# A change to a kernel

A Trainium2 kernel in raw Bass. Each change is traced through the code before it is run; then its result is given, and at the end why.

## The inputs

From the reference program:

~~~python
D_MODEL = 1024
BATCH = 1
SEQ = 512
DEPTH = 1
MIX_WIDTH = D_MODEL
ATTN_WIDTH = D_MODEL // 2
HGRN_WIDTH = MIX_WIDTH - ATTN_WIDTH
DIFF_HEADS = 4
DIFF_VDIM = ATTN_WIDTH // DIFF_HEADS
DIFF_QK = DIFF_VDIM // 2
Q_BLOCK = 128
HGRN_HEADS = 4
HGRN_DIM = HGRN_WIDTH // HGRN_HEADS
HGRN_CHUNK = 64
PEER_HEADS = 8
N_KEYS = 128
N_EXPERTS = N_KEYS * N_KEYS
PEER_TOPK = 16
PEER_QDIM = 256
PEER_QHALF = PEER_QDIM // 2
PEER_TOKEN_BLOCK = 128
N_MOD = 6
EPS = 1e-6
SPLIT_SIZES = [DIFF_HEADS * 2 * DIFF_QK, DIFF_HEADS * 2 * DIFF_QK, ATTN_WIDTH,
               HGRN_WIDTH, HGRN_WIDTH, HGRN_WIDTH, HGRN_WIDTH]
IN_COLS = sum(SPLIT_SIZES)
SPLIT_POINTS = [int(v) for v in np.cumsum(SPLIT_SIZES)[:-1]]
kernel_name = "hybrid_diffattn_hgrn2_peer_block"
_drawn_inputs = setup_inputs
def setup_inputs(seed: int = 0) -> dict:
    key = jax.random.key(seed)
    ks = jax.random.split(key, 20)
    f32 = jnp.float32
    D = D_MODEL
    nrm = lambda k, shp, s: jax.random.normal(k, shp, f32) * s
    gain = lambda k, shp: 1.0 + 0.02 * jax.random.normal(k, shp, f32)
    return {
        "x": nrm(ks[0], (BATCH, SEQ, D), 1.0),
        "c": nrm(ks[1], (BATCH, D), 1.0),
        "w_ada": nrm(ks[2], (DEPTH, D, N_MOD * D), 0.5 * D ** -0.5),
        "b_ada": nrm(ks[3], (DEPTH, N_MOD * D), 0.02),
        "g_pre_mix": gain(ks[4], (DEPTH, D)),
        "g_post_mix": gain(ks[5], (DEPTH, D)),
        "g_pre_ffn": gain(ks[6], (DEPTH, D)),
        "g_post_ffn": gain(ks[7], (DEPTH, D)),
        "w_in": nrm(ks[8], (DEPTH, D, IN_COLS), D ** -0.5),
        "lam_qk": nrm(ks[9], (DEPTH, 4, DIFF_QK), 0.1),
        "g_diff_sub": gain(ks[10], (DEPTH, DIFF_VDIM)),
        "lb_theta": nrm(ks[11], (DEPTH + 1, HGRN_WIDTH), 0.1),
        "g_hgrn_out": gain(ks[12], (DEPTH, HGRN_DIM)),
        "w_out": nrm(ks[13], (DEPTH, MIX_WIDTH, D), MIX_WIDTH ** -0.5),
        "w_pq": nrm(ks[14], (DEPTH, D, PEER_HEADS * PEER_QDIM), D ** -0.5),
        "sub_keys": nrm(ks[15], (DEPTH, PEER_HEADS, 2, N_KEYS, PEER_QHALF), PEER_QHALF ** -0.5),
        "expert_u": nrm(ks[16], (DEPTH, N_EXPERTS, D), D ** -0.5),
        "expert_v": nrm(ks[17], (DEPTH, N_EXPERTS, D), D ** -0.5),
    }
def setup_inputs(seed=0):
    import zlib
    import numpy as np
    out = dict(_drawn_inputs(seed))
    spreads = {}
    factors = {'g_post_ffn': 8.0, 'lam_qk': 3.484, 'lb_theta': 4.566, 'g_hgrn_out': 3.08}
    for name, (base, spread) in spreads.items():
        noise = np.random.default_rng([zlib.crc32(name.encode()), seed]).standard_normal(out[name].shape)
        drawn = base * np.exp(spread * noise) if base else spread * noise
        out[name] = __import__('jax').numpy.asarray(drawn.astype(out[name].dtype))
    for name, factor in factors.items():
        out[name] = (out[name] * factor).astype(out[name].dtype)
    return out
~~~

## The kernel

This version passes the check below. Parts that the changes do not touch are left out, as marked.

~~~python
from contextlib import ExitStack
import concourse.bass as bass
from concourse import mybir
F32 = mybir.dt.float32
F32R = mybir.dt.float32r
BF16 = mybir.dt.bfloat16
U32 = mybir.dt.uint32
ALU = mybir.AluOpType
ACT = mybir.ActivationFunctionType
AX_X = mybir.AxisListType.X
P = 128
D = 1024
S = 512
TT = S // P
KC = D // P
# ... lines 16 to 19 left out
PH = 8
TOPK = 16
NKEY = 128
# ... lines 23 to 27 left out
RAW = 4
SPLIT = (2, 4)
UNIT = 1024
JG = 4
GROUPS = NKEY // JG
TB = 32
DT = TT - 1
LONE = TT - DT
SD = DT * P
SO = LONE * P
NTB = SD // TB
SLOTS = PH * TOPK
FETCH = DT + RAW - 1
CHUNK_K = 16
KEPT = 28
# ... lines 43 to 45 left out
        self.sem = sem
# ... lines 47 to 51 left out
class LoopSteps:
    def __init__(self, sem, i, each):
        self.sem, self.i, self.each = sem, i, each
# ... lines 55 to 59 left out
    def done(self):
        assert self.n == self.each, self.n
class Memory:
    pass
def build(nc, a):
    with ExitStack() as outer:
        m = Memory()
        def sb(name, shape, dt=F32, stack=outer):
            return stack.enter_context(nc.sbuf_tensor(name, shape, dt))
        def sem(name):
            return outer.enter_context(nc.semaphore(name))
        m.sb, m.sem = sb, sem
# ... lines 72 to 85 left out
        m.rowg = sb("rowg", [P, 2, D])
# ... lines 87 to 89 left out
        m.gsub = sb("sub_gains", [P, 2])
        m.unit_landed = [sem(f"unit_landed{i}") for i in range(RAW)]
        m.unit_hi = sem("unit_hi")
        m.unit_lo = sem("unit_lo")
        m.unit_used = sem("unit_used")
        m.unit_evac = sem("unit_evac")
        m.units = 0
        m.evacs = 0
        stage_project(nc, a, m)
        stage_mix(nc, a, m)
        m.actT = sb("actT", [P, 2, KC, S], F32R)
        m.split = SPLIT[1]
# ... lines 102 to 108 stand in the diff
        m.iota_bf = m.room[:, at + NKEY:at + NKEY + NKEY * ROUND // 2].bitcast(BF16).rearrange("p (k t) -> p k t", t=ROUND)
        m.iota_end = at + NKEY + NKEY * ROUND // 2
        m.raw = m.sb("raw3", [P, RAW, UNIT])
        m.hl = m.sb("hl3", [P, 2, SPLIT[1], UNIT], F32R)
        stage_join(nc, a, m)
        stage_select(nc, a, m)
        m.v_raw = m.sb("v_raw", [P, JG, D])
        m.v_landed = [sem(f"v_landed{j}") for j in range(JG)]
        m.stored = [sem("stored0"), sem("stored1")]
        stage_gates(nc, a, m)
        m.gates_landed = [sem("gates_landed0"), sem("gates_landed1")]
        m.gates_in = m.sb("group_gates", [P, 2, NTB, JG, TB])
        m.acts_in = m.sb("acts_in", [P, JG, SD])
        m.kept = m.sb("kept_acts", [P, KEPT, S])
        stage_rest(nc, a, m)
        stage_experts(nc, a, m)
def units_load(nc, sp, m, src, raw, n0, count, after=None, done=0):
# ... lines 126 to 140 left out
def units_hi(nc, act, m, raw, hl, n0, count, done=0):
    def body(i, k, first):
        for u in range(done if first else 0, RAW):
# ... lines 144 to 146 left out
            nc.scalar.activation(hl[:, 0, u % m.split, :], raw[:, u, :], ACT.Copy).then_inc(m.unit_hi, 1)
# ... lines 148 to 151 left out
def unit_lo(nc, dve, m, raw, hl, u, n):
    dve.wait_ge(m.unit_hi, n + 1)
    nc.vector.tensor_tensor(hl[:, 1, u % m.split, :], raw[:, u, :], hl[:, 0, u % m.split, :].bitcast(F32),
                            ALU.subtract).then_inc(m.unit_lo, 1)
PASSES = ((0, 0), (0, 1), (1, 0))
def column_units_pe(nc, pe, m, hl, n0, e0, count, piece_lo=None):
# ... lines 158 to 199 left out
def row_units_dve(nc, dve, m, raw, hl, dst, n0, e0, groups, after=None, done=0, evac=None,
                  between=None):
# ... lines 202 to 271 left out
def split_act(nc, act, m, actT, banks, piece, transposed, bank_free, piece_lo, hi_ready, modulated, sh, between=None,
              turned=None):
    for dc in range(KC):
# ... lines 275 to 283 left out
        nc.scalar.activation(actT[:, 0, dc, :], piece[:, dc % 2, :], ACT.Copy).then_inc(hi_ready, 1)
def modulate(nc, m, out, x, modulated, sh, dc):
    if not modulated:
        return nc.scalar.activation(out, x, ACT.Copy)
    return nc.scalar.activation(out, x, ACT.Identity, scale=m.scale[:, dc:dc + 1], bias=m.mod[:, sh + dc:sh + dc + 1])
def split_dve(nc, dve, actT, piece, hi_ready, piece_lo, between=None):
    for dc in range(KC):
# ... lines 291 to 293 left out
        nc.vector.tensor_tensor(actT[:, 1, dc, :], piece[:, dc % 2, :], actT[:, 0, dc, :].bitcast(F32),
                                ALU.subtract).then_inc(piece_lo, 1)
def stage_project(nc, a, m):
# ... lines 297 to 311 left out
    with ExitStack() as own:
# ... lines 313 to 323 left out
        spare = m.projT[:, KC * S:]
# ... lines 325 to 342 left out
        def _(sp):
# ... lines 344 to 363 left out
            pair(PAIRS_FIRST[1], spare, m.ada_landed[3])
# ... lines 365 to 415 left out
        def _(act):
# ... lines 417 to 421 left out
            for t in range(TT):
                nc.scalar.activation(xn[:, t, :], x[:, t, :], ACT.Copy, scale=m.rstd[:, t:t + 1]).then_inc(xn_ready, 1)
            for dc in range(KC):
                act.wait_ge(transposed, dc + 1)
                nc.scalar.activation(xT[:, dc, :], m.psum[dc % 2][:], ACT.Copy).then_inc(bank_free, 1)
            for u in range(2):
                act.wait_ge(m.unit_landed[u], 16)
                nc.scalar.activation(hl[:, 0, u, :], raw[:, u, :], ACT.Copy).then_inc(m.unit_hi, 1)
            act.wait_ge(bank_free, KC)
            act.wait_ge(scale_ready, 1)
            for dc in range(KC):
# ... lines 433 to 437 left out
                nc.scalar.activation(m.actT[:, 0, dc, :], xT[:, dc, :], ACT.Copy).then_inc(hi_ready, 1)
# ... lines 439 to 453 left out
        def _(dve):
# ... lines 455 to 460 left out
            ada_dve(nc, dve, m, acc, spare, 1)
# ... lines 462 to 476 left out
            for dc in range(KC):
                dve.wait_ge(hi_ready, dc + 1)
                nc.vector.tensor_tensor(m.actT[:, 1, dc, :], xT[:, dc, :], m.actT[:, 0, dc, :].bitcast(F32),
                                        ALU.subtract).then_inc(piece_lo, 1)
# ... lines 481 to 493 left out
            nc.vector.tensor_tensor(theta[:, 0:HEADS], theta[:, 0:HEADS], theta[:, HEADS:2 * HEADS],
                                    ALU.subtract).then_inc(theta_diff, 1)
# ... lines 496 to 558 left out
def stage_mix(nc, a, m):
    with ExitStack() as own:
        def sb(name, shape, dt=F32):
            return m.sb(name, shape, dt, own)
# ... lines 563 to 622 left out
        def _(act):
# ... lines 624 to 626 left out
            for n in range(STEPS_A + LAST):
# ... lines 628 to 636 left out
                if n >= 3:
                    h, t = divmod(n - 3, TT)
                    act.wait_ge(attn_out, n - 2)
                    A(cat[:, t, h * HD:(h + 1) * HD], m.psum[5][:, 0:HD], ACT.Copy).then_inc(attn_read, 1)
                if 2 <= n < STEPS_A + 2:
# ... lines 642 to 645 left out
                    A(mixedT[:, n % 2, 0:k], m.psum[4][:, 0:k], ACT.Copy).then_inc(mixedT_ready, 1)
# ... lines 647 to 666 left out
                for i in KB_AT.get(n, ()):
                    act.wait_ge(kb_tr, i + 1)
                    A(kbT[:, i, :], m.psum[6 + i % 2][:], ACT.Copy).then_inc(kbT_ready, 1)
# ... lines 670 to 675 left out
            def scale_out(t):
                act.wait_ge(inverses, t + 1)
                for h in range(HEADS):
                    last = A(cat[:, t, (HEADS + h) * HD:(HEADS + h + 1) * HD], m.psum[t][:, h * HD:(h + 1) * HD],
                             ACT.Copy, scale=ss[:, 1, t, h:h + 1])
# ... lines 681 to 694 left out
        def _(dve):
# ... lines 696 to 702 left out
            m.dve.then(dve, V.tensor_tensor(lams[:, 0:1], lams[:, 3:4], lams[:, 2:3], ALU.subtract))
# ... lines 704 to 745 left out
            for n in range(STEPS_A + LAST):
# ... lines 747 to 771 left out
                if item is not None:
                    if item == 0:
# ... lines 774 to 776 left out
                        V.tensor_tensor(e, bv, ref, ALU.subtract).then_inc(diff_ready, 1)
                    elif item == "kb":
                        dve.wait_ge(f_ready, 2 * len(LEVELS))
                        e = E[:, 1, :].rearrange("p (n c) -> p n c", c=CHUNK)
                        V.tensor_tensor(e, last_b.to_broadcast([P, HEADS * NCH, CHUNK]), b_k, ALU.subtract
                                        ).then_inc(diff_ready, 1)
                    else:
# ... lines 784 to 788 left out
                        V.tensor_tensor(e, bv, ref, ALU.subtract).then_inc(diff_ready, 1)
# ... lines 790 to 913 left out
def stage_join(nc, a, m):
    h2T = m.actT
    with ExitStack() as own:
# ... lines 917 to 925 left out
        sem = m.sem
# ... lines 927 to 963 left out
        def _(act):
            A = nc.scalar.activation
            rounds = n0 // RAW
            def hi(n):
# ... lines 968 to 970 left out
                A(hl[:, 0, n % RAW, :], raw[:, n % RAW, :], ACT.Copy).then_inc(m.unit_hi, 1)
# ... lines 972 to 979 left out
            for dc in range(KC):
                act.wait_ge(cat_tr, dc + 1)
                A(catT[:, 0, dc, :], m.psum[dc % 4][:], ACT.Copy, scale=m.gsub[:, dc // HEADS:dc // HEADS + 1]
# ... lines 983 to 1003 left out
            for dc in range(KC):
# ... lines 1005 to 1012 left out
                A(h2T[:, 0, dc, :], piece[:, dc % 4, :], ACT.Copy).then_inc(hi_ready, 1)
# ... lines 1014 to 1016 left out
        def _(dve):
# ... lines 1018 to 1020 left out
            def times_gain(g, t):
                dve.wait_ge(squared, g * TT + t + 1)
                V.tensor_tensor(y[:, t, g * S:(g + 1) * S], m.psum[4 + t][:], m.rowg[:, 0, g * S:(g + 1) * S], ALU.mult
                                ).then_inc(m.unit_evac, 1)
            for dc in range(KC):
                dve.wait_ge(cat_hi, dc + 1)
                V.scalar_tensor_tensor(catT[:, 1, dc, :], m.psum[dc % 4][:], m.gsub[:, dc // HEADS:dc // HEADS + 1],
                                       catT[:, 0, dc, :].bitcast(F32), ALU.mult, ALU.subtract).then_inc(cat_lo, 1)
# ... lines 1029 to 1032 left out
            for c in range(4):
                dve.wait_ge(row_ready, c + 1)
                m.dve.then(dve, V.tensor_copy(m.rowg[:, c // 2, (c % 2) * S:(c % 2 + 1) * S], m.psum[c][:]))
# ... lines 1036 to 1066 left out
            for dc in range(KC):
                dve.wait_ge(hi_ready, dc + 1)
                V.tensor_tensor(h2T[:, 1, dc, :], piece[:, dc % 4, :], h2T[:, 0, dc, :].bitcast(F32), ALU.subtract
# ... lines 1070 to 1139 left out
PRE = GROUPS
# ... lines 1141 to 1153 left out
def stage_select(nc, a, m):
    with ExitStack() as own:
        def sb(name, shape, dt=F32):
            return m.sb(name, shape, dt, own)
        qT = sb("qT", [P, RAW, S])
        keys = sb("keys", [P, HJ * NKEY])
        raw, hl = m.raw, m.hl
        scores = sb("key_scores", [P, HJ, TT * NKEY])
        early = qT[:, 0:2, :]
        rest = sb("rest", [P, 2 * TT, NKEY])
# ... lines 1164 to 1173 left out
        n = 3 * DT * SLOTS
        slots = room[:, 0:n].rearrange("p (t w n) -> p t w n", t=DT, w=3)
        slots_u = room[:, n:n + 3 * TT * SLOTS].bitcast(U32).rearrange("p (w t n) -> p w t n", t=TT, w=3)
        chosen = room[:, TT * D - TT * SLOTS:].rearrange("p (t h k) -> p t h k", t=TT, h=PH)
        n = m.iota_end
        places = room[:, n:n + NCAND]
        token = room[:, n + NCAND:n + NCAND + LONE]
        n += NCAND + LONE
        total = room[:, n:n + TT * PH].rearrange("p (t h) -> p t h", t=TT)
        sem = m.sem
# ... lines 1184 to 1195 left out
        def _(sp):
            sp.dma_start(keys[:], a.keys).then_inc(keys_landed, 16)
            units_load(nc, sp, m, a.w_pq, raw, n0, HJ, done=RAW)
            def body(i, first):
                for u in range(RAW):
# ... lines 1201 to 1203 left out
                    if not (first and u < 2):
                        sp.wait_ge(m.unit_evac, i + (e0 + HJ + u - 1))
                        sp.dma_start(a.early[bass.ds(i + (u - 2), 1), :, :].rearrange("a p f -> p (a f)"),
                                     early[:, u % 2, :]).then_inc(early_stored[u % 2], 16)
# ... lines 1208 to 1213 left out
            for u in range(2):
                sp.wait_ge(m.unit_evac, e0 + HJ + early_units - 1 + u)
                sp.dma_start(a.early[early_units - 2 + u], early[:, u, :]).then_inc(early_stored[u], 16)
        @block.gpsimd
        def _(pool):
            g = nc.gpsimd
            for out, pattern, step in ((places, [[1, NCAND]], 0), (m.iota, [[1, NKEY]], 0),
                                       (m.iota_bf, [[1, NKEY], [0, ROUND]], 0), (token, [[P, LONE]], 1)):
                g.iota(out, pattern, base=SD if step else 0, channel_multiplier=step,
                       allow_small_or_imprecise_dtypes=True).then_inc(iota_ready, 1)
            def codes(k, b):
                pool.wait_ge(index_ready, k)
                g.tensor_copy(vf[:, b, 0], vi[:, b, 0:TT, :]).then_inc(places_ready, 1)
                g.tensor_scalar(vf[:, b, 1], vi[:, b, TT:, :], float(NKEY), None, ALU.mult).then_inc(places_ready, 1)
# ... lines 1228 to 1231 left out
            def low(n):
                u = n % RAW
                pool.wait_ge(m.unit_hi, n0 + n + 1)
                g.tensor_tensor(hl[:, 1, u, :], raw[:, u, :], hl[:, 0, u, :].bitcast(F32),
                                ALU.subtract).then_inc(m.unit_lo, 1)
# ... lines 1237 to 1242 left out
        def _(act):
            def hi(i, k, u):
                act.wait_ge(m.unit_landed[u], k * 16 + (n0 // RAW + 1) * 16)
                act.wait_ge(m.unit_used, i + (n0 - m.split + 1 + u))
                nc.scalar.activation(hl[:, 0, u % m.split, :], raw[:, u, :], ACT.Copy).then_inc(m.unit_hi, 1)
            def read_queries(i, u):
                act.wait_ge(m.unit_used, i + (n0 + u + 1))
                nc.scalar.activation(qT[:, u % RAW, :], m.psum[u % 2][:], ACT.Copy).then_inc(m.unit_evac, 1)
            def read_scores(i, u):
                act.wait_ge(scored, i + (u + 1))
                nc.scalar.activation(scores[:, bass.ds(i + u, 1), :].rearrange("p a n -> p (a n)"),
                                     m.psum[2 + u % RAW][:], ACT.Copy).then_inc(scores_read, 1)
# ... lines 1255 to 1265 left out
            def early_round(i, k, first):
                for u in range(RAW):
# ... lines 1268 to 1270 left out
                    elif not first or u >= 1:
# ... lines 1272 to 1274 left out
                        nc.scalar.activation(early[:, (u - 1) % 2, :], m.psum[(u - 1) % 2][:], ACT.Gelu
# ... lines 1276 to 1286 left out
            for t in range(DT):
                act.wait_ge(slots_tr, t + 1)
                nc.scalar.activation(m.slotsT[:, :, t * P:(t + 1) * P],
                                     m.psum[4 + t][:, 0:3 * P].rearrange("p (w n) -> p w n", w=3), ACT.Copy
# ... lines 1291 to 1293 left out
            nc.scalar.activation(early[:, 1, :], m.psum[1][:], ACT.Gelu).then_inc(m.unit_evac, 1)
            act.wait_ge(slots_read, DT)
        @block.vector
        def _(dve):
# ... lines 1298 to 1343 left out
            V.tensor_tensor(tops, tops, total.rearrange("p t h -> p (t h)").unsqueeze(2)
                            .to_broadcast([P, TT * PH, TOPK]), ALU.subtract).then_inc(shifted, 1)
# ... lines 1346 to 1348 left out
            for t in range(TT):
                to = slots[:, t, 2, :] if t < DT else m.own_gate[:, t - DT, :]
# ... lines 1351 to 1356 left out
            st.then(dve, V.tensor_scalar(slots_u[:, 0], slots_u[:, 2], NKEY - 1, None, ALU.bitwise_and))
# ... lines 1358 to 1360 left out
            for b in range(LONE):
# ... lines 1362 to 1364 left out
        def _(pe):
# ... lines 1366 to 1375 left out
            def score(i, u, first):
# ... lines 1377 to 1381 left out
                for t in range(TT):
                    last = nc.tensor.matmul(m.psum[2 + u % RAW][:, t * P:(t + 1) * P],
                                            qT[:, u % RAW, t * P:(t + 1) * P],
                                            keys[:, bass.ds((i + u) * NKEY, NKEY)], start=True, stop=True)
# ... lines 1386 to 1410 left out
    m.evacs += HJ + early_units
ROUND = 8
ACT_ROWS = 4
PER = 4
CHUNKS = ROUND // PER
GATE_PAIRS = SD // (2 * TB)
BUFS = 2
DROW = NKEY * SD + 1024
def stage_gates(nc, a, m):
    with ExitStack() as own:
        def sb(name, shape, dt=F32):
# ... lines 1422 to 1433 stand in the diff
        gated = sem("gated")
        gates_read = [sem("gates_read_by_act"), sem("gates_read_by_dve")]
        acts_stored = m.acts_stored = [sem(f"acts_stored{i}") for i in range(RAW)]
        stored = m.stored
        n0, e0 = m.units, m.evacs
        rounds = SD // ROUND
        count = rounds
        per_half = TB // ROUND
        pool_n = ROUND - ACT_ROWS
        block = own.enter_context(nc.Block())
        def chunk_bank(b, c):
            return m.psum[2 + CHUNKS * (b % BUFS) + c]
        @block.sync
        def _(sp):
            def store_acts(n):
                sp.wait_ge(m.unit_evac, e0 + n + 1)
                sp.dma_start(a.early[EARLY + n], acts[:, n % RAW, :]).then_inc(acts_stored[n % RAW], 16)
            def store_gates(q):
# ... lines 1452 to 1454 left out
                dst = a.gates[:, 0:NKEY * SD].rearrange("p (g n) -> p g n", n=NTB * JG * TB)
                sp.dma_start(dst[:, 0:GROUPS, q * JG * TB:(q + 1) * JG * TB],
                             gates[:, k, :, :].rearrange("p (g j) t -> p g (j t)", j=JG)).then_inc(stored[k], 16)
# ... lines 1458 to 1465 left out
        def _(pool):
            def body(i, first):
                for b in range(per_half):
                    pool.wait_ge(hits_ready, i * per_half + (b + 1))
                    if not (first and b < BUFS):
                        pool.wait_ge(gated, i * (per_half * CHUNKS) + (b + 1 - BUFS) * CHUNKS)
                    n = bass.ds(i * TB + b * ROUND, pool_n)
                    nc.gpsimd.tensor_tensor(
                        onehot1[:, b % BUFS, 0:pool_n, :].rearrange("p t k -> p k t"), hits[:, b % BUFS, :, 0:pool_n],
                        slotsT[:, 2, n].unsqueeze(1).to_broadcast([P, NKEY, pool_n]), ALU.mult
# ... lines 1476 to 1480 left out
        def _(act):
            A = nc.scalar.activation
            def hi(n):
                act.wait_ge(m.unit_landed[n % RAW], (n0 // RAW + n // RAW + 1) * 16)
                act.wait_ge(m.unit_used, n0 - m.split + 1 + n)
                A(hl[:, 0, n % m.split, :], raw[:, n % RAW, :], ACT.Copy).then_inc(m.unit_hi, 1)
            def gelu(n):
                act.wait_ge(m.unit_used, n0 + n + 1)
                if n >= RAW:
                    act.wait_ge(acts_stored[n % RAW], 16 * (n // RAW))
                A(acts[:, n % RAW, :], m.psum[n % 2][:], ACT.Gelu).then_inc(m.unit_evac, 1)
            def scale_rows(r):
                act.wait_ge(hits_ready, r + 1)
                if r >= BUFS:
                    act.wait_ge(gated, (r + 1 - BUFS) * CHUNKS)
                for u in range(pool_n, ROUND):
                    at = r * ROUND + u
                    last = A(onehot1[:, r % BUFS, u, :], hits[:, r % BUFS, :, u], ACT.Copy,
                             scale=slotsT[:, 2, at:at + 1])
                last.then_inc(act_rows, 1)
            def read_gates(r):
# ... lines 1502 to 1505 left out
                at = r % per_half * ROUND
                A(gates[:, k, :, at:at + PER], chunk_bank(r, 0)[:].rearrange("p (t j) -> p j t", t=PER), ACT.Copy
# ... lines 1508 to 1517 left out
        def _(dve):
            V = nc.vector
            m.dve.then(dve, V.tensor_copy(first_bf[:], slotsT[:, 0, :]))
            def low(n):
                dve.wait_ge(m.unit_hi, n0 + n + 1)
                V.tensor_tensor(hl[:, 1, n % m.split, :], raw[:, n % RAW, :], hl[:, 0, n % m.split, :].bitcast(F32),
                                ALU.subtract).then_inc(m.unit_lo, 1)
            def onehots(r):
                if r >= BUFS:
                    dve.wait_ge(gated, (r + 1 - BUFS) * CHUNKS)
                n = slice(r * ROUND, (r + 1) * ROUND)
                V.tensor_tensor(hits[:, r % BUFS], iota_bf,
                                first_bf[:, n].unsqueeze(1).to_broadcast([P, NKEY, ROUND]), ALU.is_equal
                                ).then_inc(hits_ready, 1)
                V.tensor_tensor(onehot2[:, r % BUFS], iota.unsqueeze(1).to_broadcast([P, ROUND, NKEY]),
                                slotsT[:, 1, n].unsqueeze(2).to_broadcast([P, ROUND, NKEY]), ALU.is_equal
                                ).then_inc(second_ready, 1)
            def read_second_half(r):
# ... lines 1536 to 1539 left out
                at = r % per_half * ROUND + PER
                V.tensor_copy(gates[:, k, :, at:at + PER], chunk_bank(r, 1)[:].rearrange("p (t j) -> p j t", t=PER)
# ... lines 1542 to 1549 left out
        def _(pe):
# ... lines 1551 to 1560 left out
            def round_(i, b, first):
                pe.wait_ge(pool_rows, i * per_half + (b + 1))
                pe.wait_ge(second_ready, i * per_half + (b + 1))
                for c in range(CHUNKS):
                    if not (first and b < BUFS):
                        pe.wait_ge(gates_read[c], i * per_half + (b - BUFS + 1))
                    if c == pool_n // PER:
                        pe.wait_ge(act_rows, i * per_half + (b + 1))
                    for k in range(PER):
                        u = c * PER + k
                        last = nc.tensor.matmul(chunk_bank(b, c)[:, k * NKEY:(k + 1) * NKEY],
                                                onehot1[:, b % BUFS, u, :], onehot2[:, b % BUFS, u, :],
                                                start=True, stop=True)
                    last.then_inc(gated, 1)
            def body(i, first):
                for n in range(per_half):
                    tile(i, n, first)
                    round_(i, n, first)
            body(0, True)
            with pe.Fori(1, rounds // per_half) as i:
                body(i, False)
            tile(count // per_half, 0, False)
# ... lines 1583 to 1588 stand in the diff
        sem = m.sem
        acts_stored, stored_before = m.acts_stored, SD // ROUND // RAW
        gates_landed = m.gates_landed
# ... lines 1592 to 1603 stand in the diff
        def _(sp):
            size = NTB * JG * TB
            def load_gates(g):
                if g >= 2:
                    sp.wait_ge(weighed, (g - 1) * JG)
                at = (first_group + g) * size
                sp.dma_start(gates[:, g % 2].rearrange("p b j t -> p (b j t)"), a.gates[:, at:at + size]
                             ).then_inc(gates_landed[g % 2], 16)
            def store(n):
                sp.wait_ge(weighed, n + 1)
                sp.dma_start(a.early[WEIGHED_FROM + n], kept[:, n % KEPT, :]).then_inc(acts_stored[n % RAW], 16)
            for k in range(2):
                sp.wait_ge(m.stored[k], 16 * GATE_PAIRS)
            for u in range(RAW):
                sp.wait_ge(acts_stored[u], 16 * stored_before)
            load_gates(0)
# ... lines 1620 to 1634 stand in the diff
            def hi(n):
                act.wait_ge(m.unit_landed[n % RAW], (n0 // RAW + n // RAW + 1) * 16)
                act.wait_ge(m.unit_used, n0 - m.split + 1 + n)
# ... lines 1638 to 1648 stand in the diff
            def hi_of_v(n):
                act.wait_ge(m.v_landed[n], 16)
                act.wait_ge(m.unit_used, n0 + count - RAW + n + 1)
                A(hl[:, 0, n, :], m.v_raw[:, n, :], ACT.Copy).then_inc(m.v_hi, 1)
            for n in range(count):
                if n + 2 < count:
# ... lines 1655 to 1665 stand in the diff
            def low(n):
                dve.wait_ge(m.unit_hi, n0 + n + 1)
                V.tensor_tensor(hl[:, 1, n % m.split, :], raw[:, n % RAW, :], hl[:, 0, n % m.split, :].bitcast(F32),
                                ALU.subtract).then_inc(m.unit_lo, 1)
            def weigh(n):
                g, j = divmod(n, JG)
                if j == 0:
                    dve.wait_ge(gates_landed[g % 2], (g // 2 + 1) * 16)
                dve.wait_ge(m.unit_evac, e0 + n + 1)
                part = kept[:, n % KEPT, 0:SD].rearrange("p (b t) -> p b t", t=TB)
                V.tensor_tensor(part, part, gates[:, g % 2, :, j, :], ALU.mult).then_inc(weighed, 1)
            def lo_of_v(n):
                dve.wait_ge(m.v_hi, n + 1)
                V.tensor_tensor(hl[:, 1, n, :], m.v_raw[:, n, :], hl[:, 0, n, :].bitcast(F32), ALU.subtract
                                ).then_inc(m.v_lo, 1)
# ... lines 1681 to 1693 stand in the diff
                for u in range(1 if first else 0, RAW):
                    pe.wait_ge(m.unit_lo, i + (n0 + 1 + u))
                    if not (first and u < 2):
                        pe.wait_ge(m.unit_evac, i + (e0 - 1 + u))
                    for kc in range(KC):
                        for j, (x, z) in enumerate(PASSES):
                            last = nc.tensor.matmul(m.psum[u % 2][:], hl[:, x, u % m.split, kc * P:(kc + 1) * P],
                                                    m.actT[:, z, kc, :], start=(kc == 0 and j == 0),
                                                    stop=(kc == KC - 1 and j == 2))
                    last.then_inc(m.unit_used, 1)
# ... lines 1704 to 1710 stand in the diff
    return m.psum[2 + half * DT + t]
def expert_tile(nc, pe, m, w, i, j, first, final, bank_done=None):
    pe.wait_ge(m.v_lo, i + (j + 1))
    pe.wait_ge(m.w_ready, i + (j + 1))
    places = [(t, half) for half in range(2) for t in range(DT)]
    if final:
        places.sort()
    for t, half in places:
        for k, (x, z) in enumerate(PASSES):
            last = nc.tensor.matmul(bank(m, t, half)[:], w[:, x, t * P:(t + 1) * P],
                                    m.hl[:, z, j, half * S:(half + 1) * S],
                                    start=(first and k == 0), stop=(final and k == 2))
        if final:
            last.then_inc(bank_done, 1)
    if not final:
        last.then_inc(m.v_used, 1)
def group_order():
    kinds = (("plain", 0, WEIGHED_FROM // JG), ("stored", WEIGHED_FROM // JG, (NKEY - KEPT) // JG),
             ("kept", (NKEY - KEPT) // JG, GROUPS))
    places = [((g - lo + 0.5 - 0.4 * (kind == "kept")) / (hi - lo), g, kind)
              for kind, lo, hi in kinds for g in range(lo, hi)]
    return [(g, kind) for _, g, kind in sorted(places)]
SEQUENCE = group_order()
TILES = [g * JG + j for g, _ in SEQUENCE for j in range(JG)]
def stage_experts(nc, a, m):
    with ExitStack() as own:
        def sb(name, shape, dt=F32):
            return m.sb(name, shape, dt, own)
        v_raw, v, gates, acts, kept = m.v_raw, m.hl, m.gates_in, m.acts_in, m.kept
        free = m.actT[:].rearrange("p a k s -> p (a k s)")
        w = free[:, 0:2 * JG * SD].rearrange("p (a j t) -> p a j t", a=2, j=JG)
# ... lines 1742 to 1756 stand in the diff
        fetch_landed = [sem(f"fetch_landed{i}") for i in range(FETCH)]
        act_landed = [sem("own_act_landed0"), sem("own_act_landed1")]
        fetch_read, own_weighed, own_added = sem("fetch_read"), sem("own_weighed"), sem("own_added")
        squares, roots, out_ready = sem("squares5"), sem("roots5"), sem("out_ready")
        part_ready, bank_done = sem("part_ready5"), sem("bank_done5")
        parts = sb("sumsq_parts5", [P, 2, TT])
        first_part = sb("first_part5", [P, TT])
        x2_landed, out_stored = sem("x2_landed"), sem("out_stored")
        tiles = NKEY
        chunks = SLOTS // CHUNK_K
        first_row = 8
        kinds = [kind for _, kind in SEQUENCE]
        plain_at = [n for n in range(NKEY) if kinds[n // JG] == "plain"]
        block = own.enter_context(nc.Block())
        def kind(n):
            return kinds[n // JG]
        def plain_before(n):
            return sum(JG for k in kinds[:n // JG] if k == "plain") + (n % JG if kind(n) == "plain" else 0)
        def loads_before(n):
            return sum(k != "kept" for k in kinds[:n // JG])
        def source(n):
            if kind(n) == "plain":
                return weighed[:, plain_before(n) % 3, :]
            if kind(n) == "stored":
                return acts[:, n % JG, :]
            return kept[:, (TILES[n] - WEIGHED_FROM) % KEPT, 0:SD]
        @block.sync
        def _(sp):
            size = NTB * JG * TB
            last_load = [None]
            def load_v(n):
                j = n % JG
                sp.wait_ge(v_lo, n - JG + 1)
                sp.dma_start(v_raw[:, j, :], a.v[TILES[n]]).then_inc(v_landed[j], 16)
            def load_acts(n):
                j = n % JG
                earlier = [i for i in range(n // JG) if kinds[i] != "kept"]
                if earlier:
                    sp.wait_ge(w_ready, earlier[-1] * JG + j + 1)
                if kind(n) == "stored":
                    r = TILES[n] - WEIGHED_FROM
                    sp.wait_ge(acts_stored[r % RAW], 16 * (stored_before + r // RAW + 1))
                sp.dma_start(acts[:, j, :], a.early[TILES[n], :, 0:SD]).then_inc(acts_landed[j], 16)
            def load_gates(s):
                q = plain_before(s * JG) // JG
                if q >= 2:
                    sp.wait_ge(weighed_done, (q - 1) * JG)
                at = SEQUENCE[s][0] * size
                sp.dma_start(gates[:, q % 2].rearrange("p b j t -> p (b j t)"), a.gates[:, at:at + size]
                             ).then_inc(gates_landed[q % 2], 16)
            for s in range(GROUPS + 1):
# ... lines 1808 to 1816 stand in the diff
                sp.dma_start(v_raw[:, t, :], a.x2[:, t, :]).then_inc(x2_landed, 16)
            for i, t in enumerate(LAST_TILES):
                sp.wait_ge(out_ready, i + 1)
                sp.dma_start(a.out[t * P:(t + 1) * P, :], v_raw[:, t, :]).then_inc(out_stored, 16)
            sp.wait_ge(out_stored, 16 * TT)
        @block.gpsimd
        def _(pool):
            rows_of_v = a.v.rearrange("j p d -> (j p) d")
            acts_of_u = a.early.rearrange("n p (t o) -> (n p t) o", o=1)
            def fetch_row(k):
                if k >= FETCH:
                    pool.wait_ge(fetch_read, k - FETCH + 1)
# ... lines 1829 to 1832 left out
            def fetch_act(k):
                nc.gpsimd.indirect_dma_start(
                    out=own_act[:, k:k + 1], out_offset=None, in_=acts_of_u,
# ... lines 1836 to 1839 left out
            for u in range(RAW):
                pool.wait_ge(acts_stored[u], 16 * (stored_before + (NKEY - WEIGHED_FROM) // RAW))
            for k in range(CHUNK_K):
                fetch_act(k)
            for c in range(chunks):
                if 1 <= c < chunks - 1:
                    pool.wait_ge(own_weighed, c)
                for k in range(c * CHUNK_K, (c + 1) * CHUNK_K):
                    if c < chunks - 1:
                        fetch_act(k + CHUNK_K)
                    if k + FETCH < SLOTS:
                        fetch_row(k + FETCH)
        @block.scalar
        def _(act):
            A = nc.scalar.activation
            def hi_of_w(n):
                if kind(n) == "plain":
                    act.wait_ge(weighed_done, plain_before(n) + 1)
                elif kind(n) == "stored":
                    act.wait_ge(acts_landed[n % JG], (loads_before(n) + 1) * 16)
                if n >= JG:
                    act.wait_ge(v_used, n - JG + 1)
                A(w[:, 0, n % JG, :], source(n), ACT.Copy).then_inc(w_hi, 1)
            def hi_of_v(n):
                j = n % JG
                act.wait_ge(v_landed[j], (n // JG + 1) * 16)
                if n >= JG:
# ... lines 1867 to 1875 stand in the diff
                    if t < DT:
                        act.wait_ge(bank_done, 2 * t + half + 1)
                        x = bank(m, t, half)[:]
                    else:
                        act.wait_ge(own_added, 1)
                        x = y[:, t, half * S:(half + 1) * S]
                    A(square[:, half, :], x, ACT.Square, accum_out=parts[:, half, t:t + 1]).then_inc(squares, 1)
                    act.wait_ge(squares, 2 * i + half + 1)
                act.wait_ge(part_ready, i + 1)
                A(m.rstd[:, t:t + 1], parts[:, 1, t:t + 1], ACT.Sqrt, bias=first_part[:, t:t + 1], scale=1.0 / D
                  ).then_inc(roots, 1)
        @block.vector
        def _(dve):
            V = nc.vector
            def weigh(n):
                if kind(n) != "plain":
                    return
                j, i = n % JG, plain_before(n)
                q = i // JG
                if j == 0:
                    dve.wait_ge(gates_landed[q % 2], ((rest_groups + 1 - q % 2) // 2 + q // 2 + 1) * 16)
                dve.wait_ge(acts_landed[j], (loads_before(n) + 1) * 16)
                if i >= 3:
                    dve.wait_ge(w_ready, plain_at[i - 3] + 1)
                V.tensor_tensor(weighed[:, i % 3, :].rearrange("p (b t) -> p b t", t=TB),
                                acts[:, j, :].rearrange("p (b t) -> p b t", t=TB), gates[:, q % 2, :, j, :],
                                ALU.mult).then_inc(weighed_done, 1)
            def lo_of_v(n):
                j = n % JG
                dve.wait_ge(v_hi, n + 1)
                V.tensor_tensor(v[:, 1, j, :], v_raw[:, j, :], v[:, 0, j, :].bitcast(F32), ALU.subtract
                                ).then_inc(v_lo, 1)
            def lo_of_w(n):
                dve.wait_ge(w_hi, n + 1)
                V.tensor_tensor(w[:, 1, n % JG, :], source(n), w[:, 0, n % JG, :].bitcast(F32), ALU.subtract
                                ).then_inc(w_ready, 1)
            def weigh_own(c):
                dve.wait_ge(act_landed[c % 2], 16 * CHUNK_K * (c // 2 + 1))
                ks = slice(c * CHUNK_K, (c + 1) * CHUNK_K)
                V.tensor_tensor(w3[:, ks], own_act[:, ks], m.own_gate[:, 0, ks], ALU.mult).then_inc(own_weighed, 1)
                dve.wait_ge(own_weighed, c + 1)
            def add_row(k):
                dve.wait_ge(fetch_landed[k % FETCH], 16 * (k // FETCH + 1))
                total = own_sum[k % 2]
                if k < 2:
                    ins = V.tensor_scalar(total, fetched[k % FETCH], w3[:, k:k + 1], None, ALU.mult)
                else:
                    dve.wait_ge(fetch_read, k - 1)
                    ins = V.scalar_tensor_tensor(total, fetched[k % FETCH], w3[:, k:k + 1], total, ALU.mult, ALU.add)
                ins.then_inc(fetch_read, 1)
            def own_rows(n):
                steps = tiles - first_row
                i = n - first_row
                if i >= 0:
                    for k in range(i * SLOTS // steps, (i + 1) * SLOTS // steps):
                        if k % CHUNK_K == 0:
# ... lines 1932 to 1941 stand in the diff
            V.tensor_tensor(y[:, DT, :], own_sum[0], own_sum[1], ALU.add).then_inc(own_added, 1)
            dve.wait_ge(x2_landed, 16 * TT)
            dve.wait_ge(own_added, 1)
            for i, t in enumerate(LAST_TILES):
                for half in range(2):
                    part = y[:, t, half * S:(half + 1) * S]
                    dve.wait_ge(squares, 2 * i + half + 1)
                    if half == 0:
                        V.tensor_scalar(first_part[:, t:t + 1], parts[:, 0, t:t + 1], 1.0 / D, EPS, ALU.mult, ALU.add
                                        ).then_inc(part_ready, 1)
                    x = bank(m, t, half)[:] if t < DT else part
                    m.dve.then(dve, V.tensor_tensor(part, x, m.rowg[:, 1, half * S:(half + 1) * S], ALU.mult))
                dve.wait_ge(roots, i + 1)
                m.dve.then(dve, V.reciprocal(m.rstd[:, t:t + 1], m.rstd[:, t:t + 1]))
                V.scalar_tensor_tensor(v_raw[:, t, :], y[:, t, :], m.rstd[:, t:t + 1], v_raw[:, t, :], ALU.mult,
                                       ALU.add).then_inc(out_ready, 1)
# ... lines 1958 to 1964 stand in the diff
            for j in range(JG):
                expert_tile(nc, pe, m, w[:, :, j, :], NKEY - JG, j, False, j == JG - 1, bank_done)
def kernel(**inputs):
    import numpy as np
    import concourse.bacc as bacc
    from concourse.bass_utils import run_bass_kernel_spmd
    def get(name):
        return np.asarray(inputs[name])
    def columns(w):
        n = w.shape[1] // P
        return w.reshape(KC, P, n, P).transpose(2, 1, 0, 3).reshape(n, P, KC * P)
# ... lines 1976 to 1983 left out
    arrays = {
# ... lines 1985 to 1997 left out
        "keys": get("sub_keys")[0].transpose(3, 0, 1, 2).reshape(P, HJ * NKEY),
        "u": get("expert_u")[0].reshape(NKEY, NKEY, KC, P).transpose(1, 3, 2, 0).reshape(NKEY, P, D),
        "v": get("expert_v")[0].reshape(NKEY, NKEY, D).transpose(1, 0, 2),
# ... lines 2001 to 2007 left out
    a.early = nc.dram_tensor("early_activations", (PRE * JG, P, S), F32).ap()
    a.gates = nc.dram_tensor("expert_gates", (P, DROW), F32).ap()
# ... lines 2010 to 2013 left out
~~~

## The check

Each version is built for the chip and then run in the instruction-level simulator with its race detector on. The run must end, and the outputs must be finite and agree with the reference within bounds. A version can fail by a data race, a semaphore race, a deadlock, NaN or inf, wrong values, a read of memory that it has not written, or a refusal by the build. The simulator fills memory that was never written with NaN and refuses most reads of bytes that still belong to an earlier tile.

## Change 1, to the kernel above

~~~diff
--- before.py
+++ after.py
@@ -102,7 +102,10 @@
         m.slotsT = sb("slotsT", [P, 3, SD])
         m.own_index = sb("own_index", [P, LONE, SLOTS], U32)
         m.own_at = sb("own_at", [P, LONE, SLOTS], U32)
-        m.own_gate = sb("own_gate", [P, LONE, SLOTS])
+        spare = m.rowg[:, 0, :]
+        m.own_gate = spare[:, 0:LONE * SLOTS].rearrange("p (b n) -> p b n", b=LONE)
+        m.own_act = spare[:, LONE * SLOTS:(LONE + 1) * SLOTS]
+        m.own_weights = spare[:, (LONE + 1) * SLOTS:(LONE + 2) * SLOTS]
         m.room = m.rows[:].rearrange("p t d -> p (t d)")
         at = 3 * (DT + TT) * SLOTS
         m.iota = m.room[:, at:at + NKEY]
@@ -1422,12 +1425,12 @@
             return m.sb(name, shape, dt, own)
         slotsT, raw, hl = m.slotsT, m.raw, m.hl
         iota, iota_bf = m.iota, m.iota_bf
-        gates = sb("gates", [P, 2, NKEY, TB])
-        first_bf = sb("first_bf", [P, SD], BF16)
-        hits = sb("first_hits", [P, BUFS, NKEY, ROUND], BF16)
+        acts = sb("gate_acts", [P, RAW, S])
         onehot1 = sb("onehot1", [P, BUFS, ROUND, NKEY])
         onehot2 = sb("onehot2", [P, BUFS, ROUND, NKEY])
-        acts = sb("gate_acts", [P, RAW, S])
+        hits = sb("first_hits", [P, BUFS, NKEY, ROUND], BF16)
+        first_bf = sb("first_bf", [P, SD], BF16)
+        gates = sb("gates", [P, 2, NKEY, TB])
         sem = m.sem
         hits_ready, second_ready = sem("hits_ready"), sem("second_ready")
         pool_rows, act_rows = sem("pool_rows"), sem("act_rows")
@@ -1583,6 +1586,8 @@
     m.units += count
     m.evacs += count
 WEIGHED_FROM = EARLY + SD // ROUND
+CLEAR = 5
+MADE = 2
 def stage_rest(nc, a, m):
     with ExitStack() as own:
         raw, hl, kept, gates = m.raw, m.hl, m.kept, m.gates_in
@@ -1592,12 +1597,13 @@
         weighed = sem("rest_weighed")
         m.v_hi, m.v_lo, m.w_hi, m.w_ready = sem("v_hi"), sem("v_lo"), sem("w_hi"), sem("w_ready")
         m.v_used = sem("v_used")
-        m.w0 = m.sb("first_weighed", [P, 2, SD], F32R)
+        m.w0 = m.sb("first_weighed", [P, MADE, 2, SD], F32R)
+        m.acts_landed = [sem(f"acts_landed{j}") for j in range(JG)]
         n0, e0 = m.units, m.evacs
         count = NKEY - WEIGHED_FROM
-        assert SEQUENCE[0][1] == "kept"
-        first = TILES[0] - WEIGHED_FROM
-        source = kept[:, first % KEPT, 0:SD]
+        assert SEQUENCE[0][1] == "kept" and SEQUENCE[1][1] == "plain"
+        def first_kept(n):
+            return kept[:, (TILES[n] - WEIGHED_FROM) % KEPT, 0:SD]
         first_group = WEIGHED_FROM // JG
         block = own.enter_context(nc.Block())
         @block.sync
@@ -1620,15 +1626,22 @@
             load_gates(1)
             for u in range(2):
                 sp.wait_ge(m.early_stored[u], 16 * EARLY // 2)
-            for j in range(JG):
-                sp.dma_start(m.v_raw[:, j, :], a.v[TILES[j]]).then_inc(m.v_landed[j], 16)
-            for n in range(RAW, count + RAW):
+            for n in range(RAW, count + RAW + 2):
+                if n % JG == 1 and 3 <= n // JG < 7:
+                    j = n // JG - 3
+                    sp.dma_start(m.v_raw[:, j, :], a.v[TILES[j]]).then_inc(m.v_landed[j], 16)
                 if n < count:
                     sp.wait_ge(m.unit_lo, n0 + n - RAW + 1)
                     sp.dma_start(raw[:, n % RAW, :], a.u[WEIGHED_FROM + n]).then_inc(m.unit_landed[n % RAW], 16)
-                store(n - RAW)
+                if n >= RAW + 2:
+                    store(n - RAW - 2)
                 if n % JG == 3 and 2 <= n // JG < count // JG:
                     load_gates(n // JG)
+            for j in range(JG):
+                sp.dma_start(m.acts_in[:, j, :], a.early[TILES[JG + j], :, 0:SD]).then_inc(m.acts_landed[j], 16)
+            for j in range(MADE):
+                sp.wait_ge(m.v_lo, j + 1)
+                sp.dma_start(m.v_raw[:, j, :], a.v[TILES[JG + j]]).then_inc(m.v_landed[j], 16)
         @block.scalar
         def _(act):
             A = nc.scalar.activation
@@ -1638,11 +1651,9 @@
                 A(hl[:, 0, n % m.split, :], raw[:, n % RAW, :], ACT.Copy).then_inc(m.unit_hi, 1)
             def gelu(n):
                 act.wait_ge(m.unit_used, n0 + n + 1)
-                if n == 0:
+                if n == CLEAR:
                     for k in range(2):
                         act.wait_ge(m.stored[k], 16 * GATE_PAIRS)
-                    for u in range(RAW):
-                        act.wait_ge(acts_stored[u], 16 * stored_before)
                 if n >= KEPT:
                     act.wait_ge(acts_stored[n % RAW], 16 * (stored_before + (n - KEPT) // RAW + 1))
                 A(kept[:, n % KEPT, :], m.psum[n % 2][:], ACT.Gelu).then_inc(m.unit_evac, 1)
@@ -1655,11 +1666,12 @@
                     hi(n + 2)
                 if n >= 1:
                     gelu(n - 1)
-            hi_of_v(0)
-            act.wait_ge(weighed, first + 1)
-            A(m.w0[:, 0, :], source, ACT.Copy).then_inc(m.w_hi, 1)
-            hi_of_v(1)
+            for n in range(MADE):
+                hi_of_v(n)
+                act.wait_ge(weighed, TILES[n] - WEIGHED_FROM + 1)
+                A(m.w0[:, n, 0, :], first_kept(n), ACT.Copy).then_inc(m.w_hi, 1)
             gelu(count - 1)
+            hi_of_v(MADE)
         @block.vector
         def _(dve):
             V = nc.vector
@@ -1681,13 +1693,18 @@
             for n in range(count):
                 if n + 2 < count:
                     low(n + 2)
-                if n >= 1:
+                if n == 3:
+                    weigh(0)
+                    weigh(1)
+                if n >= 3:
                     weigh(n - 1)
-            lo_of_v(0)
-            dve.wait_ge(m.w_hi, 1)
-            V.tensor_tensor(m.w0[:, 1, :], source, m.w0[:, 0, :].bitcast(F32), ALU.subtract).then_inc(m.w_ready, 1)
-            lo_of_v(1)
+            for n in range(MADE):
+                lo_of_v(n)
+                dve.wait_ge(m.w_hi, n + 1)
+                V.tensor_tensor(m.w0[:, n, 1, :], first_kept(n), m.w0[:, n, 0, :].bitcast(F32), ALU.subtract
+                                ).then_inc(m.w_ready, 1)
             weigh(count - 1)
+            lo_of_v(MADE)
         @block.tensor
         def _(pe):
             def body(i, first):
@@ -1704,7 +1721,7 @@
             body(0, True)
             with pe.Fori(1, count // RAW) as k:
                 body(k * RAW, False)
-            expert_tile(nc, pe, m, m.w0, 0, 0, True, False)
+            expert_tile(nc, pe, m, m.w0[:, 0], 0, 0, True, False)
     m.units += count
     m.evacs += count
 def bank(m, t, half):
@@ -1742,15 +1759,14 @@
         weighed = m.slotsT
         square = m.raw[:, 0, :].rearrange("p (i t) -> p i t", i=2)
         own_sum = [m.rows[:, DT, :], m.raw[:, RAW - 1, :]]
-        own_act = sb("own_act", [P, SLOTS])
-        w3 = sb("own_weights", [P, SLOTS])
+        own_act, w3 = m.own_act, m.own_weights
         y = m.rows
         fetched = [m.rows[:, t, :] for t in range(DT)] + [m.raw[:, t, :] for t in range(RAW - 1)]
         sem = m.sem
         v_landed = m.v_landed
         gates_landed = m.gates_landed
         rest_groups = (NKEY - WEIGHED_FROM) // JG
-        acts_landed = [sem(f"acts_landed{j}") for j in range(JG)]
+        acts_landed = m.acts_landed
         v_hi, v_lo, weighed_done = m.v_hi, m.v_lo, sem("weighed_done")
         w_hi, w_ready, v_used = m.w_hi, m.w_ready, m.v_used
         acts_stored, stored_before = m.acts_stored, SD // ROUND // RAW
@@ -1808,9 +1824,9 @@
                 if s < GROUPS and kinds[s] == "plain":
                     load_gates(s)
                 for j in range(JG):
-                    if s < GROUPS and kinds[s] != "kept":
+                    if 2 <= s < GROUPS and kinds[s] != "kept":
                         load_acts(s * JG + j)
-                    if 1 <= s < GROUPS:
+                    if 1 <= s < GROUPS and not (s == 1 and j < MADE):
                         load_v(s * JG + j)
             for t in range(TT):
                 sp.wait_ge(v_lo, tiles - JG + t + 1)
@@ -1867,9 +1883,9 @@
                     act.wait_ge(v_used, n - JG + 1)
                 A(v[:, 0, j, :], v_raw[:, j, :], ACT.Copy).then_inc(v_hi, 1)
             for n in range(tiles):
-                if n + 1 < tiles:
+                if MADE <= n + 1 < tiles:
                     hi_of_w(n + 1)
-                if n + 2 < tiles:
+                if MADE < n + 2 < tiles:
                     hi_of_v(n + 2)
             for i, t in enumerate(LAST_TILES):
                 for half in range(2):
@@ -1932,10 +1948,10 @@
                             weigh_own(k // CHUNK_K)
                         add_row(k)
             for n in range(tiles):
-                if n + 2 < tiles:
+                if MADE < n + 2 < tiles:
                     weigh(n + 2)
                     lo_of_v(n + 2)
-                if n + 1 < tiles:
+                if MADE <= n + 1 < tiles:
                     lo_of_w(n + 1)
                 own_rows(n)
             dve.wait_ge(fetch_read, SLOTS)
@@ -1958,7 +1974,7 @@
         @block.tensor
         def _(pe):
             for j in range(1, JG):
-                expert_tile(nc, pe, m, w[:, :, j, :], 0, j, False, False)
+                expert_tile(nc, pe, m, m.w0[:, j] if j < MADE else w[:, :, j, :], 0, j, False, False)
             with pe.Fori(1, GROUPS - 1) as g:
                 for j in range(JG):
                     expert_tile(nc, pe, m, w[:, :, j, :], g * JG, j, False, False)
~~~

### Trace

1. Hunks in order.
   - build: `own_gate`, `own_act` and `own_weights` become views of `m.rowg[:, 0, :]`.
   - stage_gates: the five tensors are allocated in another order.
   - rest: constants `CLEAR = 5` and `MADE = 2`; `m.w0` becomes [P,2,2,SD]; `m.acts_landed` is created here; helper `first_kept`.
   - rest sync: v loads move into the loop, stores lag by two more, and four `acts_in` loads and two v loads are added.
   - rest scalar: the stored wait moves to n == 5 and the `acts_stored` wait goes; two tiles are prepared, then `hi_of_v(2)`.
   - rest vector: weighing starts at n = 3; two tiles are prepared, then `lo_of_v(2)`.
   - rest PE and experts PE: `m.w0[:, 0]` and `m.w0[:, 1]`.
   - experts: own tensors dropped; sync, scalar and vector skip what was done earlier.

2. Are the `rowg` row 0 bytes dead? Printed users of row 0 are the copies from `m.psum[c]` and `times_gain`, both in stage_join on DVE. `own_gate` (columns 0:128) is written in stage_select, on DVE too. Columns 128:256 and 256:384 are written in stage_experts. The final gain reads `m.rowg[:, 1, ...]`, 4096 bytes further on. `own_act` is filled by `fetch_act` before `weigh_own` waits on `act_landed`, and `w3` is written before `add_row` reads it. Shapes stay [P,1,128] and [P,128]. No printed reader of row 0 remains after join.

3. Overlay of stage_gates and its successors, in bytes from a common base. Gates stage: acts 0-8192, onehot1 to 16384, onehot2 to 24576, hits to 28672, first_bf to 29440, gates 29440-62208. Afterwards: gates_in 0-12288, acts_in 12288-18432, kept from 18432 at 2048 a slot. Slot 4 is 26624-28672; slot 5 is 28672-30720. Does any of slots 0 to 4 touch `gates`, which store DMAs may still read? No, slot 5 is the first, exactly `CLEAR`.

4. The removed wait on `acts_stored` guarded `acts`. Those bytes now lie under gates_in only. Its writer is `load_gates`, behind sync's waits `16 * stored_before` for all four semaphores. For slots 0 to 4 the old tenants are onehot2 and hits. onehot2 is read by PE, and `gelu(0)` waits for `unit_used` of a tile issued behind those rounds; matmuls complete in order. hits are read before those rounds by Pool and ACT, whose `pool_rows` and `act_rows` PE waits for. Closed without needing the block boundary.

5. `gelu(5)` waits `stored[k]` at 16*6 each: 384/64 = 6 pairs per half. Slots 5 to 27 are written later on the same queue, and `weigh` follows `unit_evac`. At n = 28 the wait is `acts_stored[0] >= 16*13`: twelve `store_acts` DMAs plus `store(0)`. Sync waited for the twelve before issuing more, so no other increment can meet it.

6. Rest sync against vector, first trips. Sync n = 4, 5: loads units 4, 5 after `unit_lo` n0+1, n0+2. n = 6: loads unit 6, then `store(0)` waits `weighed >= 1`. Vector n = 0..3: low(2), low(3), low(4), low(5), then weigh(0), (1), (2). low(5) needs unit 5, already issued. No cycle.

7. Middle trip: sync n = 11 loads unit 11 (`unit_lo` n0+8), does `store(5)` (weighed 6), then `load_gates(2)` waits weighed 4. Vector reaches weigh(8) at n = 9 after low(11), whose load is issued before. weigh(8) needs gates 2, whose predecessors on sync need only six weighings. In general `store(n-6)` needs weigh(n-6), which stands behind low(n-3); unit n-3 is loaded. The loop ends at n = count+5 with `store(count-1)`; that needs the final `weigh(count-1)`, which awaits no later sync item.

8. v loads: n = 13, 17, 21, 25 give j = 0..3, all inside the range since count is at least KEPT. They stay after the `early_stored` waits, which protected the old query bytes under v_raw.

9. Tail. `SEQUENCE[0]` is group 25 (0.1/7 = 0.014), so tiles 0 and 1 are 100 and 101, relative indices count-28 and count-27. Both were weighed long before. `hi_of_v(0..2)` wait for unit_used n0+count-3, -2, -1, exactly the last reader of hl slots 0, 1, 2. Could PE's last unit wait for the delayed `gelu(count-1)`? It waits for `e0+count-2`, given by gelu(count-3), inside the loop. The first expert tile writes banks 2 to 7; gelu reads bank 1. Counts at the end: v_hi 3, v_lo 3, w_hi 2, w_ready 2.

10. Added loads. `acts_in` receives `a.early[TILES[4+j]]`. Is group 1 of the sequence plain? The assert says so, and the smallest plain place is group 0, hence rows 0 to 3. Their stores fall under the `early_stored` or `acts_stored` waits sync already made. v_raw slots 0 and 1 are reloaded after `v_lo >= j+1`, which follows both readers. v_landed[j] goes 16 to 32 only after ACT's wait for 16 was met.

11. Experts, scalar: n = 0 does nothing; n = 1 hi_of_w(2), hi_of_v(3); n = 2 hi_of_w(3), hi_of_v(4) with v_landed[0] at 32. Vector: n = 1 lo_of_v(3), lo_of_w(2); n = 2 weigh(4), lo_of_v(4), lo_of_w(3). lo_of_v(3) wants v_hi 4, lo_of_w(2) wants w_hi 3: both match. weigh(4) wants acts_landed[0] at 16*(0+1), given in rest.

12. Experts, sync: s = 1 loads only j = 2, 3, waiting v_lo 3 and 4. s = 2 `load_acts` if not kept: earlier[-1] = 1, so w_ready 5+j, meaning the s = 1 tile has been weighed and split. PE j = 1 reads `m.w0[:, 1]` at w_ready 2; j = 2, 3 read `w`. Order of counts is kept, and accumulation continues with start False.

13. Space in bytes at stage_experts: rowg 8192, rows 16384 (its allocation is not printed; TT*D), actT 32768, slotsT 4608, own_index and own_at 1024, raw3 16384, hl3 32768, v_raw 16384, gates_in 12288, acts_in 6144, kept 57344, w0 6144, small 56. Sum 210488 against about 212992 usable, leaving 2504 for the tensors of the omitted lines. The net growth there is 3072-1536 = 1536. The omitted allocations cannot be totalled, so this stays a small risk.

14. Legality: the new operands are plain SBUF slices starting at partition 0, copies and subtracts of forms already present; DMAs touch SBUF and DRAM only.

15. Weighing: every count and overlay closes. The riskiest new access is kept slots 0 to 4 being written while gate stores may be in flight; it closes through `if n == CLEAR` with `gates` starting at byte 29440. The remaining doubt is the unprinted part of the space total. The forecast is a pass.

Verdict before the run: it passes the check (chance of passing: 87 in 100).

### Result

The version passed the check.

## Why change 1 passed

A near version deadlocked:

~~~text
DeadlockException: Deadlock detected!
simulate(): machine quiescent with 41 timeline(s) still parked — deadlock:
  core 0 I-6705: parked on SemWait { wait: SyncWait { sync_type: semaphore, id: 226, ant_name: Some("rest_weighed"), wait_mode: sem_ge_imm, wait_value: Some(1), wait_reg: None }, receive_overhead_ns: 0 }
  core 0 I-6952: parked on SemWait { wait: SyncWait { sync_type: semaphore, id: 104, ant_name: Some("unit_landed1"), wait_mode: sem_ge_imm, wait_value: Some(544), wait_reg: None }, receive_overhead_ns: 4 }
[cut]
~~~

From that version to this one:

~~~diff
--- before.py
+++ after.py
@@ -1627,5 +1627,5 @@
             for u in range(2):
                 sp.wait_ge(m.early_stored[u], 16 * EARLY // 2)
-            for n in range(RAW, count + RAW):
+            for n in range(RAW, count + RAW + 2):
                 if n % JG == 1 and 3 <= n // JG < 7:
                     j = n // JG - 3
@@ -1634,5 +1634,6 @@
                     sp.wait_ge(m.unit_lo, n0 + n - RAW + 1)
                     sp.dma_start(raw[:, n % RAW, :], a.u[WEIGHED_FROM + n]).then_inc(m.unit_landed[n % RAW], 16)
-                store(n - RAW)
+                if n >= RAW + 2:
+                    store(n - RAW - 2)
                 if n % JG == 3 and 2 <= n // JG < count // JG:
                     load_gates(n // JG)
~~~

The delicate place is the `stage_rest` sync queue. The vector loop delays its first product: `if n == 3:` runs `weigh(0)` only after `low(5)`, which needs unit 5 in `raw` and split by ACT. Sync must therefore issue the load of unit 5 before it blocks on `weighed >= 1`. `if n >= RAW + 2:` with `store(n - RAW - 2)` does this: trips n = 4 and 5 only load, and `store(0)` comes at n = 6. The bound `count + RAW + 2` keeps the last stores.

The near version called `store(n - RAW)`, so `store(0)` stood at n = 4, ahead of the load of unit 5. Its message shows I-6705 parked on `rest_weighed` for 1, the wait in `store(0)`. I-6952 is parked on `unit_landed1` for 544 = 34 * 16. For unit 5, `(n0 // RAW + n // RAW + 1) * 16` gives 544 if `n0 // RAW` is 32, so this is likely ACT's `hi(5)`. The cycle is `store(0)`, `weigh(0)`, `low(5)`, `hi(5)`, load 5, `store(0)`.

The rule comes from the code: each queue issues in order, and a wait blocks all behind it. Early writes into `kept` stay clear of `gates`, because slot 5, the first to touch it, waits under `if n == CLEAR`.

The trace in hindsight. The forecast was right. Step 6 decided it: it ran both queues' first trips and found unit 5 issued before `store(0)`. Steps 3 to 5 correctly place the overlay and the wait at slot 5.

Step 5 gives too little reason for "so no other increment can meet it": `store(4)`, `store(8)` and later ones also increment `acts_stored[0]`, and those up to `store(20)` are issued before unit 28 is loaded. By the Trainium skill's "DMA: Bandwidth & Descriptors", DMAs in flight on one semaphore can jointly fill a count. The checker accepted it; a chip was not run.

Step 1 miscounts: it speaks of five tensors in `stage_gates`, but the new order covers six (`acts`, `onehot1`, `onehot2`, `hits`, `first_bf`, `gates`), as step 3 lists them. Nothing rests on that count.

Step 13 rested on left-out allocations; the pass settles that the space suffices.

To carry over. When a consumer's first step is delayed behind a later preparation step, recount the first trips of the load queue: the load that preparation needs must be issued before the queue waits on the consumer.
